# A change to a kernel

A Trainium2 kernel in Tile for eight cores. Each change is traced through the code before it is run; then its result is given, and at the end why.

## The inputs

From the reference program:

~~~python
D_MODEL = 2048
BATCH = 1
SEQ = 512
DEPTH = 1
N_META = 16
EPS = 1e-6
MLA_HEADS = 16
Q_LORA = 512
KV_LORA = 512
QK_NOPE = 128
QK_ROPE = 64
V_HEAD = 128
ROPE_THETA = 10000.0
Q_BLOCK = 128
SSM_WIDTH = 1024
SSM_GROUP = 16
SSM_GROUPS = SSM_WIDTH // SSM_GROUP
SSM_STATE = 64
DT_MIN = 1e-3
DT_MAX = 1e-1
N_BRANCH = 2
D_FF = -(-8 * D_MODEL // (3 * 256)) * 256
OFF_Q = Q_LORA
OFF_KV = OFF_Q + KV_LORA
OFF_KR = OFF_KV + QK_ROPE
OFF_U = OFF_KR + SSM_WIDTH
IN_WIDTH = OFF_U + N_BRANCH * D_MODEL
kernel_name = "hybrid_mla_s5_gated_block"
~~~

## The kernel

This version passes the check below. Parts that the changes do not touch are left out, as marked.

~~~python
import math
import numpy as np
import concourse.bass as bass
from concourse import mybir
AF = mybir.ActivationFunctionType
ALU = mybir.AluOpType
AX = mybir.AxisListType
BF = mybir.dt.bfloat16
HF = mybir.dt.float16
F32 = mybir.dt.float32
ALL = ("core_a", "core_b", "hbm")
GROUPS = [list(range(8))]
D = 2048
T = 528
NT = 512
NM = 16
EPS = 1e-6
OFF_KR = 1024
OFF_U = 1088
OFF_G = 2112
FF = 704
NC = 132
INV2PI = 0.15915494309189535
TWOPI = 6.283185
MAGIC = 12582912.0
NEG = -1.0e30
# ... lines 27 to 48 left out
class Arena:
    def __init__(self, pool, limit):
        self.pool, self.limit, self.used = pool, limit, []
    def __call__(self, name, shape, dtype, life):
# ... lines 53 to 63 left out
        return self.pool.tile(shape, dtype, name=name, tag=name, offset=off)
def _host_tables():
    half = 32
    freqs = (10000.0 ** (-np.arange(half, dtype=np.float32) / half)).astype(np.float32)
    ang = np.arange(T, dtype=np.float32)[:, None] * freqs[None, :]
    c, s = np.cos(ang).T, np.sin(ang).T
    cos = np.concatenate([c, c, c, c], 0)
    sin = np.concatenate([-s, s, -s, s], 0)
    return np.concatenate([cos, sin], 1).astype(np.float16)
ORDERED = {mybir.EngineType.PE, mybir.EngineType.DVE, mybir.EngineType.Activation, mybir.EngineType.Pool}
def kernel(tc, ins, outs):
    with tc.manual_schedule(engines=ORDERED):
        _body(tc, ins, outs)
def _body(tc, ins, outs):
    nc = tc.nc
    out = outs[0]
    V, S, G, PE = nc.vector, nc.scalar, nc.gpsimd, nc.tensor
    pid = nc.partition_id()
    streams = [0]
    def gather(dst, src, pattern="R p f -> S p R f"):
        streams[0] += 1
        with tc.collective(replica_groups=GROUPS, shared_outs=[dst], sems=1, stream=f"s{streams[0] % 4}") as cc:
            (recv,) = cc.sems
            inc = cc.remote_dma_broadcast_einops(dst, src, remote_sem=recv, repeat=pattern)
            cc.wait_inc(recv, inc, acquire=[dst])
    def after(dma, inst):
        tc.add_manual_dep(dma.ins, inst.ins.name,
                          mybir.DependencyInfo(mybir.DependencyClass.Sync, mybir.DependencyReason.DATA), reason="order of loads")
    with tc.sbuf_pool(name="sb", bufs=1) as pool, tc.psum_pool(name="pp", bufs=1) as pp:
        al = Arena(pool, 207 * 1024)
        def P1(name="ps", dtype=F32, w=512):
            return pp.tile([128, w], dtype, tag="ps", bufs=4, name=name)
        def P2(name="ps2"):
            return pp.tile([128, 1024], F32, tag="ps2", bufs=2, name=name)
# ... lines 98 to 102 left out
        V.memset(identf[:], 0.0)
        xm = al("xm", [128, D], BF, (0, 0))
        V.memset(xm[:], 0.0)
        warm = al("warm", [128, 512], BF, (0, 0))
        G.memset(warm[:], 0.0)
# ... lines 108 to 112 left out
        cst = al("cst", [128, 4], F32, (0, 99))
        for i, v in enumerate([EPS, -0.5 * math.log(192.0), 0.25 * TWOPI]):
            V.memset(cst[:, i:i + 1], v)
        c_eps, c_sc, c_q = cst[:, 0:1], cst[:, 1:2], cst[:, 2:3]
        w_in = ins["w_in"]
        xq = [al(f"xq{q}", [128, 4, 512], BF, (0, 0)) for q in range(4)]
        wqkv = [al(f"wqkv{q}", [128, 4, 128], BF, (0, 0)) for q in range(4)]
        def load_x(q):
            nc.sync.dma_start(out=xq[q][:], in_=ins["x"][0, :, 512 * q:512 * q + 512].rearrange("(i p) c -> p i c", p=128))
        def load_w(q):
            nc.sync.dma_start(out=wqkv[q][:], in_=w_in[0, 512 * q:512 * q + 512, bass.ds(pid * 128, 128)].rearrange("(k p) c -> p k c", p=128))
        for f, q in ((load_x, 0), (load_x, 1), (load_w, 0), (load_x, 2), (load_w, 1), (load_x, 3), (load_w, 2), (load_w, 3)):
            f(q)
        ms = al("ms", [128, 256], BF, (0, 0))
        nc.scalar.dma_start(out=ms[:], in_=ins["meta_tokens"][:, :].rearrange("t (s c) -> (t s) c", s=8))
        nc.scalar.dma_start(out=gm[0:16, :], in_=ins["norm_mix"][0, :].rearrange("(k p) -> k p", p=128))
        nc.scalar.dma_start(out=gm[16:20, :], in_=ins["norm_q"][0, :].rearrange("(k p) -> k p", p=128))
        nc.scalar.dma_start(out=gm[20:24, :], in_=ins["norm_kv"][0, :].rearrange("(k p) -> k p", p=128))
        nc.scalar.dma_start(out=xm[0:NM, :], in_=ins["meta_tokens"][:, :])
        S.preload_act_table_set("natural_log_exp_and_others")
        ropetab = nc.inline_tensor(_host_tables(), name="ropetab")
        ropek = al("ropek", [128, 2, 66], HF, (0, 3))
        for a in range(2):
            nc.sync.dma_start(out=ropek[:, a, :], in_=ropetab[:, bass.ds(pid * 66 + a * T, 66)])
        wkr = al("wkr", [128, 16, 64], BF, (0, 2))
        nc.sync.dma_start(out=wkr[:], in_=w_in[0, :, OFF_KR:OFF_U].rearrange("(k p) c -> p k c", p=128))
        L4 = (0, 4)
        lre = al("lre", [128, 4], BF, L4)
        lim = al("lim", [128, 4], BF, L4)
        lst = al("lst", [128, 4], BF, L4)
        for g2 in range(2):
            rows = slice(64 * g2, 64 * g2 + 64)
            nc.sync.dma_start(out=lre[rows, :], in_=ins["ssm_lambda_re"][0].rearrange("(j g) n -> g n j", g=2)[g2])
            nc.sync.dma_start(out=lim[rows, :], in_=ins["ssm_lambda_im"][0].rearrange("(j g) n -> g n j", g=2)[g2])
            nc.sync.dma_start(out=lst[rows, :], in_=ins["ssm_log_step"][0].rearrange("(j g) -> g j", g=2)[g2:g2 + 1].to_broadcast([64, 4]))
        wu = al("wu", [128, 16, 128], BF, (0, 2))
        for z in range(2):
            nc.sync.dma_start(out=wu[:, 8 * z:8 * z + 8], in_=w_in[0, 1024 * z:1024 * z + 1024, bass.ds(pid * 128 + OFF_U, 128)].rearrange("(k p) c -> p k c", p=128))
        wg = al("wg", [128, 2, 16, 256], BF, (0, 4))
        def load_g(b, z):
            return nc.sync.dma_start(out=wg[:, b, 8 * z:8 * z + 8], in_=w_in[0, 1024 * z:1024 * z + 1024, bass.ds(pid * 256 + OFF_G + b * D, 256)].rearrange("(k p) c -> p k c", p=128))
        load_g(0, 0)
        load_g(0, 1)
        wq = al("wq", [128, 4, 384], BF, (0, 3))
        bre = al("bre", [128, 4, 16], BF, L4)
        bim = al("bim", [128, 4, 16], BF, L4)
        cn = [al(f"cn{i}", [128, 2, 64], BF, L4) for i in range(2)]
        dbf = al("dbf", [128, 4], BF, L4)
        rope = al("rope", [128, 2, NT], HF, (0, 3))
        rope_d = lambda: nc.sync.dma_start(out=rope[:], in_=ropetab[:].rearrange("p (a t) -> p a t", a=2)[:, :, NM:T])
        selm = al("selm", [128, 16], F32, (0, 1))
        V.memset(selm[:], 1.0)
        G.affine_select(out=selm[:], in_=selm[:], compare_op=ALU.is_ge, fill=0.0, base=0, pattern=[[-8, 16]], channel_multiplier=1)
        G.affine_select(out=selm[:], in_=selm[:], compare_op=ALU.is_ge, fill=0.0, base=7, pattern=[[8, 16]], channel_multiplier=-1)
# ... lines 167 to 170 left out
        gmb = al("gmb", [128, 16], BF, (0, 2))
# ... lines 172 to 179 left out
        wqg = []
        def lat_mm(k):
            for c in range(2):
                PE.matmul(lat_ps[:, 512 * c:512 * c + 264], lhsT=wqg[k // 4][:, k % 4, :], rhs=xT[:, k, 264 * c:264 * c + 264],
                          start=(k == 0), stop=(k == 15))
        def square(q, i):
            S.activation(junk[:], xq[q][:, i, :], AF.Square, accum_out=ss[:, i, q:q + 1])
        mylat = al("mylat", [128, T + 76], HF, (0, 1))
        G.memset(mylat[:, T + 10:T + 76], 0.0)
        identh = al("identh", [128, 128], HF, (0, 3))
        V.tensor_copy(identh[:], ident[:])
        sst = al("sst", [128, 5], F32, (0, 1))
        V.memset(sst[:], 1.0)
        tri = al("tri", [128, 128], BF, (0, 4))
        Wr = al("Wr", [128, 4, 7, 32], BF, L4)
        Wi = al("Wi", [128, 4, 7, 32], BF, L4)
        ctr = al("ctr", [128, 4, 32], BF, L4)
        cti = al("cti", [128, 4, 32], BF, L4)
        qr = al("qr", [128, 2, NT], HF, (0, 4))
        vv = al("vv", [128, 5, 256], BF, (0, 4))
        pw = al("pw", [128, 8], F32, L4)
        cio = al("cio", [128, NC + 4], F32, L4)
        ioi = al("ioi", [128, NC], mybir.dt.int32, L4)
        G.memset(tri[:], 0.0)
        G.affine_select(out=tri[:], in_=tri[:], compare_op=ALU.is_ge, fill=NEG, base=0,
                        pattern=[[-1, 128]], channel_multiplier=1)
        for t in (ctr, cti):
            G.memset(t[:], 0.0)
        G.memset(vv[:, 0, :], 0.0)
        for i, v in enumerate((1, 2, 3, 4, 3, 2, 1)):
            G.memset(pw[:, i:i + 1], float(v))
        G.iota(ioi[:], pattern=[[1, NC]], base=1, channel_multiplier=0)
        G.tensor_copy(cio[:, 0:NC], ioi[:])
        for k in range(16):
            q, kk = divmod(k, 4)
            tp = P1("tp", BF, 1024)
            for i in range(4):
                PE.transpose(tp[:, 128 * i:128 * i + 128], xq[q][:, i, 128 * kk:128 * kk + 128], ident[:])
            if kk == 0:
                for i in range(4 if q == 3 else 3):
                    square(q, i)
                if q == 0:
                    S.activation(junk[:, 0:256], ms[:], AF.Square, accum_out=ssm[:])
            V.tensor_copy(xT[:, k, NM:T], tp[:, 0:NT])
            if k == 0:
                gps_ = P1("gmps", BF, 1024)
                PE.transpose(gps_[:, 0:128], gm[:], ident[:])
                V.tensor_copy(gmb[:], gps_[:, 0:16])
                V.tensor_copy(gmf[:], gps_[:, 0:24])
                V.tensor_copy(glatf[:], gmf[:, bass.ds(pid + 16, 1)])
            if k == 1:
                tm_ = P1("tpm", BF, 1024)
                for m in range(16):
                    PE.transpose(tm_[:, NM * m:NM * m + NM], xm[:, 128 * m:128 * m + 128], ident[:, 0:NM])
                V.tensor_copy(xT[:, :, 0:NM], tm_[:, 0:256].rearrange("p (k t) -> p k t", k=16))
            if kk == 0:
                t = al(f"wqg{q}", [128, 4, 128], HF, (0, 0))
                (V if q == 3 else G).tensor_tensor(t[:], wqkv[q][:], gmb[:, 4 * q:4 * q + 4].unsqueeze(2).to_broadcast([128, 4, 128]), ALU.mult)
                wqg.append(t)
                if q < 3:
                    G.memset((Wr, Wi, qr)[q][:], 0.0)
            if kk == 1 and q < 3:
                V.scalar_tensor_tensor(junk2[:], xq[q][:, 3, :], 1.0, xq[q][:, 3, :], ALU.mult, ALU.mult, accum_out=ss[:, 3, q:q + 1])
            if k == 12:
# ... lines 244 to 246 left out
            if k == 13:
                V.tensor_reduce(sst[:, 1:5], ss[:], AX.X, ALU.add)
                lnt = al("lnt", [128, 5], F32, (0, 1))
                rbt = al("rbt", [128, 5], F32, (0, 1))
                rb2t = al("rb2t", [128, 5], F32, (0, 3))
                S.activation(lnt[:], sst[:], AF.Ln, bias=c_eps, scale=1.0 / D)
                S.activation(rbt[:], lnt[:], AF.Exp, scale=-0.5)
                S.activation(rb2t[:], lnt[:], AF.Exp, scale=-1.0)
            if k >= 3:
                lat_mm(k - 3)
        lat_mm(13)
        ebm, eb = P1("ebm"), P1("eb")
        PE.matmul(ebm[:, 0:NM], lhsT=rbt[:, 0:1].to_broadcast([128, 128]), rhs=identf[:, 0:NM], start=True, stop=True)
        for i in range(4):
            PE.matmul(eb[:, 128 * i:128 * i + 128], lhsT=rbt[:, i + 1:i + 2].to_broadcast([128, 128]), rhs=identf[:], start=True, stop=True)
        lat_mm(14)
        lat_mm(15)
        def two(ap):
            return ap.rearrange("p (c n) -> p c n", c=2)
        def tiny(name, w=4):
            return al(name, [128, w], F32, L4)
        lr, li, st = tiny("lr"), tiny("li"), tiny("st")
        lrs, ph, kk_, tau, tau4 = tiny("lrs"), tiny("ph"), tiny("kk"), tiny("tau"), tiny("tau4")
        tm, lm, mg = tiny("tm", 28), tiny("lm", 28), tiny("mg", 28)
        cs, rn = tiny("cs", 56), tiny("rn", 56)
        rn4 = tiny("rn4")
        rb = al("rb", [128, T], F32, (1, 4))
        latsq = al("latsq", [128, T], BF, (1, 1))
        latv = two(lat_ps[:])[:, :, 0:264]
        def hT_on(E, k):
            if E is S:
                S.activation(hT[:, k, :], xT[:, k, :], AF.Copy, scale=gmf[:, k:k + 1])
            else:
                V.tensor_scalar(hT[:, k, :], xT[:, k, :], gmf[:, k:k + 1], None, ALU.mult)
        def m7():
            return pw[:, 0:7].unsqueeze(1).to_broadcast([128, 4, 7])
        def v4(ap, b):
            return ap.rearrange("p (j m) -> p j m", j=4)
        def bc(ap, m):
            return ap.unsqueeze(2).to_broadcast([128, 4, m])
        den, t1, t2, nr = tiny("den"), tiny("t1"), tiny("t2"), tiny("nr")
        df = tiny("df")
        chain1 = [
            lambda: V.tensor_copy(lr[:], lre[:]),
            lambda: V.tensor_copy(li[:], lim[:]),
            lambda: V.tensor_tensor(lrs[:], lr[:], st[:], ALU.mult),
            lambda: V.tensor_tensor(ph[:], li[:], st[:], ALU.mult),
            lambda: V.tensor_tensor(v4(lm[:], 7), bc(lrs[:], 7), m7(), ALU.mult),
            lambda: V.tensor_scalar(kk_[:], ph[:], INV2PI, MAGIC, ALU.mult, ALU.add),
        ]
        chain2 = [
            lambda: V.tensor_scalar(kk_[:], kk_[:], MAGIC, None, ALU.subtract),
        ] + [
            (lambda c=c: V.scalar_tensor_tensor(ph[:], kk_[:], -c, ph[:], ALU.mult, ALU.add))
            for c in (6.28125, 1.9340515136718750e-03, 1.2556659146887157e-06)
        ] + [
            lambda: V.tensor_scalar(tau[:], ph[:], INV2PI, None, ALU.mult),
            lambda: V.tensor_scalar(tau4[:], tau[:], 4.0, None, ALU.mult),
            lambda: V.tensor_scalar(rn4[:], tau4[:], MAGIC, None, ALU.add),
            lambda: V.tensor_scalar(rn4[:], rn4[:], MAGIC, None, ALU.subtract),
            lambda: V.tensor_tensor(tau4[:], tau4[:], rn4[:], ALU.subtract),
        ]
        def chain3():
            V.tensor_tensor(v4(tm[:], 7), bc(tau[:], 7), m7(), ALU.mult)
            V.tensor_scalar(cs[:, 0:28], tm[:], 0.25, None, ALU.add)
            V.tensor_copy(cs[:, 28:56], tm[:])
            V.tensor_scalar(rn[:], cs[:], MAGIC, None, ALU.add)
            V.tensor_scalar(rn[:], rn[:], MAGIC, None, ALU.subtract)
            V.tensor_tensor(cs[:], cs[:], rn[:], ALU.subtract)
            V.reciprocal(den[:], den[:])
        def weave(chain, ks):
            ks = list(ks)
            while chain or ks:
                if chain:
                    chain.pop(0)()
                if ks:
                    hT_on(V, ks.pop(0))
        S.activation(st[:], lst[:], AF.Exp)
        hT_on(S, 0)
        hT_on(S, 1)
        S.activation(rb[:, 0:NM], ebm[:, 0:NM], AF.Copy)
        S.activation(rb[:, NM:264], eb[:, 0:248], AF.Copy)
        S.activation(rb[:, 264:T], eb[:, 248:512], AF.Copy)
        S.activation(two(latsq[:]), latv, AF.Square)
        wkg = al("wkg", [128, 16, 128], HF, (1, 2))
        for E, sl in ((V, slice(0, 8)), (G, slice(8, 16))):
            E.tensor_tensor(wkg[:, sl, 0:64], wkr[:, sl], gmb[:, sl].unsqueeze(2).to_broadcast([128, 8, 64]), ALU.mult)
        weave(chain1[:2], [15, 14])
        V.tensor_copy(wkg[:, :, 96:128], wkg[:, :, 0:32])
        G.tensor_copy(wkg[:, :, 64:96], wkg[:, :, 32:64])
        G.tensor_tensor(den[:], lr[:], lr[:], ALU.mult)
        G.tensor_tensor(t1[:], li[:], li[:], ALU.mult)
        G.tensor_tensor(den[:], den[:], t1[:], ALU.add)
        weave(chain1[2:], [13, 12])
        chain2.pop(0)()
        chain2.pop(0)()
        kr_ps = P1("krps")
        u_ps = P2("ups")
        order = [0, 1, 15, 14, 13, 12, 2, 11, 10, 3, 9, 8, 4, 5, 6, 7]
        def u_mm(n):
            k = order[n]
            for c in range(2):
                PE.matmul(u_ps[:, 512 * c:512 * c + 264], lhsT=wu[:, k, :], rhs=hT[:, k, 264 * c:264 * c + 264],
                          start=(n == 0), stop=(n == 15))
        for k in range(16):
            PE.matmul(kr_ps[:, 0:66], lhsT=wkg[:, k, :], rhs=xT[:, k, bass.ds(pid * 66, 66)], start=(k == 0), stop=(k == 15))
            if k % 2 and k < 12:
                u_mm(k // 2)
        ka = al("ka", [64, 66], F32, (1, 3))
        kb = al("kb", [64, 66], F32, (1, 3))
        V.scalar_tensor_tensor(mylat[:, 0:264], lat_ps[:, 0:264], glatf[:, 0:1], rb[:, 0:264], ALU.mult, ALU.mult)
        V.scalar_tensor_tensor(mylat[:, 264:T], lat_ps[:, 512:776], glatf[:, 0:1], rb[:, 264:T], ALU.mult, ALU.mult)
        V.tensor_tensor(ka[:], kr_ps[0:64, 0:66], ropek[0:64, 0, :], ALU.mult)
        V.tensor_tensor(kb[:], kr_ps[64:128, 0:66], ropek[64:128, 1, :], ALU.mult)
        CH = [(0, 128)] + [(NM + 128 * i, NM + 128 * i + 128) for i in range(4)]
        st_ps = P1("stps")
        for c, (a, b) in enumerate(CH):
            PE.matmul(st_ps[:, c:c + 1], lhsT=latsq[:, a:b], rhs=ones[:, 0:1], start=True, stop=True)
        V.tensor_tensor(ka[:], ka[:], kb[:], ALU.add)
        mst = mylat[:, T:T + 10].bitcast(BF).rearrange("p (c z) -> p c z", z=2)
        V.tensor_copy(mst[:, :, 0], st_ps[:, 0:5])
        V.tensor_tensor(mylat[0:64, T + 10:T + 76], ka[:], rb[0:64, bass.ds(pid * 66, 66)], ALU.mult)
        mylat_i = V.tensor_tensor(mst[:, :, 1], st_ps[:, 0:5], mst[:, :, 0], ALU.subtract)
        lat = al("lat", [128, 8, T + 76], HF, (1, 3))
        gather(lat[:], mylat[:])
        S.activation(mg[:], lm[:], AF.Exp)
        for k in range(2, 8):
            hT_on(S, k)
        weave(chain2, [11, 10, 9, 8])
        for n in range(6, 16):
            u_mm(n)
        wqs = al("wqs", [128, 4, 128], BF, (0, 3))
        wqp = al("wqp", [128, 4, 128], BF, (0, 3))
        d = nc.sync.dma_start(out=wq[:], in_=ins["w_q_up"][0].rearrange("(k p) c -> p k c", p=128))
        after(d, mylat_i)
        wkv = al("wkv", [128, 4, 512], BF, (1, 3))
        d = nc.sync.dma_start(out=wkv[:], in_=ins["w_kv_up"][0].rearrange("(k p) c -> p k c", p=128))
        after(d, mylat_i)
        for g2 in range(2):
            rows = slice(64 * g2, 64 * g2 + 64)
            after(nc.sync.dma_start(out=bre[rows], in_=ins["ssm_b_re"][0].rearrange("(j g) n p -> g n j p", g=2)[g2]), mylat_i)
            after(nc.sync.dma_start(out=bim[rows], in_=ins["ssm_b_im"][0].rearrange("(j g) n p -> g n j p", g=2)[g2]), mylat_i)
        for i, n in enumerate(("ssm_c_re", "ssm_c_im")):
            for dup in range(2):
                after(nc.sync.dma_start(out=cn[i][:, dup, :], in_=ins[n][0].rearrange("g p n -> (g p) n")), mylat_i)
        for t in range(4):
            after(nc.sync.dma_start(out=dbf[32 * t:32 * t + 32, :], in_=ins["ssm_d"][0].rearrange("(j g) p -> (g p) j", g=2)), mylat_i)
        after(rope_d(), mylat_i)
        for b, z in ((1, 0), (1, 1)):
            after(load_g(b, z), mylat_i)
        wgu = [al(f"wgu{c}", [128, 4, 2 * FF], BF, ((4, 4, 5, 5)[c], 7)) for c in range(4)]
        def load_ffn(c, dep):
            t = wgu[c]
            rows = slice(512 * c, 512 * c + 512)
            g_, u_ = ins["w_ffn_gate"][0, rows, :], ins["w_ffn_up"][0, rows, :]
            for o, src in ((t[:, :, 0:FF], g_), (t[:, :, FF:FF + 64], u_[:, 640:704]), (t[:, :, FF + 64:2 * FF], u_[:, 0:640])):
                d = nc.sync.dma_start(out=o, in_=src.rearrange("(k p) c -> p k c", p=128))
                after(d, dep)
        krope = al("krope", [128, 8, 66], HF, (2, 4))
        krf = krope[:].rearrange("p r t -> p (r t)")
        uT = al("uT", [128, T], BF, (2, 4))
        U = al("U", [128, 4, NC], BF, (2, 4))
        EC = al("EC", [128, 4 * NC], BF, (1, 4))
        ES = al("ES", [128, 4 * NC], BF, (1, 4))
# ... lines 411 to 414 left out
        def s5_tables():
            V.tensor_tensor(v4(tha[:], NC), tau4[:].unsqueeze(2).to_broadcast([128, 4, NC]),
                            cio[:, 0:NC].unsqueeze(1).to_broadcast([128, 4, NC]), ALU.mult)
            for rr, a in ((rnc, 0.25), (rns, 0.0)):
                V.tensor_scalar(rr[:], tha[:], a, MAGIC, ALU.add, ALU.add)
                V.scalar_tensor_tensor(rr[:], rr[:], MAGIC, tha[:], ALU.subtract, ALU.subtract)
            chain3()
            V.tensor_copy(rho[:], v4(mg[:], 7)[:, :, 3:4].to_broadcast([128, 4, NC]))
            V.memset(rho[:, :, 0:1], 0.0)
        def s5_sin():
            S.activation(EC[:], rnc[:], AF.Sin, scale=-TWOPI, bias=c_q)
            S.activation(ES[:], rns[:], AF.Sin, scale=-TWOPI)
            S.activation(cs[:], cs[:], AF.Sin, scale=TWOPI)
            S.preload_act_table_set("natural_log_exp_and_others")
        ar, ai = tiny("ar", 28), tiny("ai", 28)
        cfr, cfi = tiny("cfr"), tiny("cfi")
        bbr, bbi = al("bbr", [128, 4, 16], F32, L4), al("bbi", [128, 4, 16], F32, L4)
        u1, u2 = al("u1", [128, 4, 16], F32, L4), al("u2", [128, 4, 16], F32, L4)
        u3, u4 = al("u3", [128, 4, 16], F32, L4), al("u4", [128, 4, 16], F32, L4)
        x1, x2 = al("x1", [128, 4, 3, 16], F32, (1, 4)), al("x2", [128, 4, 3, 16], F32, (1, 4))
        x3, x4 = al("x3", [128, 4, 3, 16], F32, (1, 4)), al("x4", [128, 4, 3, 16], F32, (1, 4))
# ... lines 436 to 439 left out
        Mt = al("Mt", [128, 4, 128], BF, (1, 4))
        Wt = al("Wt", [128, 2, 4, 128], BF, (1, 4))
        def s5_b():
            G.tensor_copy(df[:], dbf[:])
            G.tensor_tensor(ar[:], mg[:], cs[:, 0:28], ALU.mult)
            G.tensor_tensor(ai[:], mg[:], cs[:, 28:56], ALU.mult)
            a1r, a1i = v4(ar[:], 7)[:, :, 0], v4(ai[:], 7)[:, :, 0]
            G.tensor_scalar(nr[:], a1r, -1.0, None, ALU.add)
            G.tensor_tensor(t1[:], nr[:], lr[:], ALU.mult)
            G.tensor_tensor(t2[:], a1i, li[:], ALU.mult)
            G.tensor_tensor(cfr[:], t1[:], t2[:], ALU.add)
            G.tensor_tensor(cfr[:], cfr[:], den[:], ALU.mult)
            G.tensor_tensor(t1[:], a1i, lr[:], ALU.mult)
            G.tensor_tensor(t2[:], nr[:], li[:], ALU.mult)
            G.tensor_tensor(cfi[:], t1[:], t2[:], ALU.subtract)
            G.tensor_tensor(cfi[:], cfi[:], den[:], ALU.mult)
            G.tensor_tensor(u1[:], bc(cfr[:], 16), bre[:], ALU.mult)
            G.tensor_tensor(u2[:], bc(cfi[:], 16), bim[:], ALU.mult)
            G.tensor_tensor(u3[:], bc(cfr[:], 16), bim[:], ALU.mult)
            G.tensor_tensor(u4[:], bc(cfi[:], 16), bre[:], ALU.mult)
            G.tensor_tensor(bbr[:], u1[:], u2[:], ALU.subtract)
            G.tensor_tensor(bbi[:], u3[:], u4[:], ALU.add)
            arb = v4(ar[:], 7)[:, :, 4:7].unsqueeze(3).to_broadcast([128, 4, 3, 16])
            aib = v4(ai[:], 7)[:, :, 4:7].unsqueeze(3).to_broadcast([128, 4, 3, 16])
            br3 = bbr[:].unsqueeze(2).to_broadcast([128, 4, 3, 16])
            bi3 = bbi[:].unsqueeze(2).to_broadcast([128, 4, 3, 16])
            G.tensor_tensor(x1[:], arb, br3, ALU.mult)
            G.tensor_tensor(x2[:], aib, bi3, ALU.mult)
            G.tensor_tensor(x3[:], arb, bi3, ALU.mult)
            G.tensor_tensor(x4[:], aib, br3, ALU.mult)
            for g2 in range(2):
                rows, cols = slice(64 * g2, 64 * g2 + 64), slice(16 * g2, 16 * g2 + 16)
                G.tensor_tensor(Wr[rows, :, 0:3, cols], x1[rows], x2[rows], ALU.subtract)
                G.tensor_copy(Wr[rows, :, 3, cols], bbr[rows])
                G.tensor_tensor(Wi[rows, :, 0:3, cols], x3[rows], x4[rows], ALU.add)
                G.tensor_copy(Wi[rows, :, 3, cols], bbi[rows])
        def s5_c():
            arb = v4(ar[:], 7)[:, :, 0:4].unsqueeze(3).to_broadcast([128, 4, 4, 32])
            aib = v4(ai[:], 7)[:, :, 0:4].unsqueeze(3).to_broadcast([128, 4, 4, 32])
            cr4 = ctr[:].unsqueeze(2).to_broadcast([128, 4, 4, 32])
            ci4 = cti[:].unsqueeze(2).to_broadcast([128, 4, 4, 32])
            G.tensor_tensor(y1[:], arb, cr4, ALU.mult)
            G.tensor_tensor(y2[:], aib, ci4, ALU.mult)
            G.tensor_tensor(y3[:], arb, ci4, ALU.mult)
            G.tensor_tensor(y4[:], aib, cr4, ALU.mult)
            G.tensor_tensor(Vr[:], y1[:], y2[:], ALU.add)
            G.tensor_tensor(Vi[:], y3[:], y4[:], ALU.subtract)
        def s5_ct():
            for i, ct in enumerate((ctr, cti)):
                tp = P1("ctp", BF, 1024)
                PE.transpose(tp[:, 0:128], cn[i][:].rearrange("p a n -> p (a n)"), ident[:])
                for g2 in range(2):
                    rows = slice(64 * g2, 64 * g2 + 64)
                    V.tensor_scalar(ct[rows, :, 16 * g2:16 * g2 + 16],
                                    tp[rows, 0:128].rearrange("p (j c) -> p j c", j=4)[:, :, 16 * g2:16 * g2 + 16],
                                    1.0 if i == 0 else -1.0, None, ALU.mult)
        def s5_wt():
            for i, w in enumerate((Wr, Wi)):
                tp = P1("wtp", BF, 1024)
                for j in range(4):
                    PE.transpose(tp[:, 128 * j:128 * j + 128], w[:, j, 0:4, :].rearrange("p i c -> p (i c)"), ident[:])
                S.activation(Wt[:, i].rearrange("p j c -> p (j c)"), tp[:, 0:512], AF.Copy)
        mpsl = []
        def s5_mt_mm():
            mps = P1("mps")
            mpsl.append(mps)
            for j in range(4):
                for t in range(4):
                    o = mps[:, 128 * j + 32 * t:128 * j + 32 * t + 32]
                    PE.matmul(o, lhsT=Wr[:, j, 3 - t:7 - t, :], rhs=ctr[:, j, :], start=True, stop=False)
                    PE.matmul(o, lhsT=Wi[:, j, 3 - t:7 - t, :], rhs=cti[:, j, :], start=False, stop=True)
        def s5_mt():
            mps = mpsl[0]
            for j in range(4):
                V.scalar_tensor_tensor(Mt[:, j, :], ident[:], df[:, j:j + 1], mps[:, 128 * j:128 * j + 128], ALU.mult, ALU.add)
        LS = (3, 4)
# ... lines 516 to 520 left out
        def s5_inject():
            for i, dst in enumerate((wrb, wib)):
                ps = P2("wps2")
                for j in range(4):
                    o = 512 * (j // 2) + NC * (j % 2)
                    PE.matmul(ps[:, o:o + NC], lhsT=Wt[:, i, j, :], rhs=U[:, j, :], start=True, stop=True)
                S.activation(two(dst[:]), two(ps[:])[:, :, 0:264], AF.Copy)
        def scan_a2():
            V.tensor_tensor(wr2[:], sa[:], sb[:], ALU.add)
            V.tensor_tensor(wi2[:], sc[:], sd[:], ALU.subtract)
        def scan_a():
            V.tensor_tensor(sa[:], wrb[:], EC[:], ALU.mult)
            V.tensor_tensor(sb[:], wib[:], ES[:], ALU.mult)
            V.tensor_tensor(sc[:], wib[:], EC[:], ALU.mult)
            V.tensor_tensor(sd[:], wrb[:], ES[:], ALU.mult)
        def scan_b(i):
            rf_ = rho[:].rearrange("p j c -> p (j c)")
            V.tensor_tensor_scan((wrb, wib)[i][:], rf_, (wr2, wi2)[i][:], 0.0, ALU.mult, ALU.add)
        def scan_c():
            V.tensor_tensor(sa[:], wrb[:], EC[:], ALU.mult)
            V.tensor_tensor(sb[:], wib[:], ES[:], ALU.mult)
            V.tensor_tensor(sc[:], wrb[:], ES[:], ALU.mult)
            V.tensor_tensor(sd[:], wib[:], EC[:], ALU.mult)
            V.tensor_tensor(Xr[:].rearrange("p j c -> p (j c)"), sa[:], sb[:], ALU.subtract)
            V.tensor_tensor(Xi[:].rearrange("p j c -> p (j c)"), sc[:], sd[:], ALU.add)
# ... lines 546 to 548 left out
        def s5_y():
            y_ps = P1("yps")
            for j in range(4):
                o = y_ps[:, 128 * j:128 * j + 128]
                PE.matmul(o, lhsT=Mt[:, j, :], rhs=U[:, j, 4:NC], start=True, stop=False)
                PE.matmul(o, lhsT=Vr[:, j].rearrange("p t c -> p (t c)"), rhs=Xr[:, j, 3:NC - 1], start=False, stop=False)
                PE.matmul(o, lhsT=Vi[:, j].rearrange("p t c -> p (t c)"), rhs=Xi[:, j, 3:NC - 1], start=False, stop=True)
            return y_ps
        def s5_out(y_ps):
            S.activation(gy[:], y_ps[:], AF.Gelu_apprx_tanh)
            for j in range(4):
                for t in range(4):
                    E = (G, V, S, V)[t]
                    r = (E.copy if E is S else E.tensor_copy)(yT[32 * j:32 * j + 32, :].rearrange("p (c t) -> p c t", t=4)[:, :, t],
                                      gy[32 * t:32 * t + 32, 128 * j:128 * j + 128])
            gather(yag[:], yT[:])
            return r
# ... lines 566 to 568 left out
        def gate(n):
            bj, part_ = divmod(n, 2)
            b, j = divmod(bj, 2)
            if part_ == 0:
                gate_ps[bj] = P1("gps")
            ps = gate_ps[bj]
            for k in range(8 * part_, 8 * part_ + 8):
                PE.matmul(ps[:], lhsT=wg[:, b, k, 128 * j:128 * j + 128], rhs=hT[:, k, NM:T], start=(k == 0), stop=(k == 15))
        def gate_out(bj):
            gate_n.append(V.tensor_tensor(zg[:, bj, :], gate_ps[bj][:], rb[:, NM:T], ALU.mult))
        rq = al("rq", [128, NT], HF, (3, 3))
# ... lines 580 to 583 left out
        SS = al("SS", [128, 2, 5], F32, (3, 3))
# ... lines 585 to 588 left out
        VT = CH
        def up_q(lhs):
            ps = P1("qps")
            for k in range(4):
                PE.matmul(ps[:], lhsT=lhs(k), rhs=lat[:, k, NM:T], start=(k == 0), stop=(k == 3))
            return ps
# ... lines 595 to 621 left out
        def s5_u():
          for j in range(4):
            for t in range(4):
                (S.copy if t < 3 else G.tensor_copy)(U[32 * t:32 * t + 32, j, :], uT[32 * j:32 * j + 32, :].rearrange("p (c t) -> p c t", t=4)[:, :, t])
# ... lines 626 to 665 left out
        PT = [al(f"PT{h}", [128, 5, NT], BF, (3, 4)) for h in range(2)]
        Pts = {}
        def score(t):
            h, i = divmod(t, 4)
            W = 144 + 128 * i
            nb = i + 2
            sps = P2("sps")
            qsl = slice(128 * i, 128 * i + 128)
            for a, b in [(0, min(W, 512)), (512, W)]:
                if a >= b:
                    continue
                PE.matmul(sps[:, a:b], lhsT=qn[:, h, qsl], rhs=kn[:, h, a:b], start=True, stop=False)
                PE.matmul(sps[:, a:b], lhsT=qr[:, h, qsl], rhs=krf[:, a:b], start=False, stop=False)
                m0 = 16 + 128 * i
                x, y = max(a, m0), b
                PE.matmul(sps[:, x:y], lhsT=ident[:], rhs=tri[:, x - m0:y - m0], start=False, stop=True)
            Pt = al(f"P{t}", [128, W], BF, (3, 4))
            mx = al(f"mx{h}{i}", [128, 1], F32, (3, 4))
            V.tensor_reduce(mx[:], sps[:, 0:W], AX.X, ALU.max, negate=True)
            sm = al(f"sm{h}{i}", [128, 1], F32, (3, 4))
            S.activation(Pt[:, 0:W], sps[:, 0:W], AF.Exp, bias=mx[:, 0:1], accum_out=sm[:, 0:1])
            Pts[t] = (Pt, sm, W)
        def norm(t):
            Pt, sm, W = Pts[t]
            V.reciprocal(sm[:], sm[:])
            return V.tensor_scalar(Pt[:, 0:W], Pt[:, 0:W], sm[:, 0:1], None, ALU.mult)
        def trans(t, E="S"):
            h, i = divmod(t, 4)
            nb = i + 2
            tp = P1("ptp", BF, 1024)
            for b in range(nb):
                a, z = CH[b]
                PE.transpose(tp[:, 128 * b:128 * b + 128], Pts[t][0][:, a:z], ident[:])
            dst = PT[h][:, 0:nb, 128 * i:128 * i + 128]
            src = tp[:, 0:nb * 128].rearrange("p (b q) -> p b q", b=nb)
            if E == "S":
                S.activation(dst, src, AF.Copy)
            else:
                V.tensor_copy(dst, src)
        def pv(h):
            ops = P1("ops")
            for b in range(5):
                q0 = 128 * max(b - 1, 0)
                PE.matmul(ops[:, q0:NT], lhsT=vv[:, b, 128 * h:128 * h + 128], rhs=PT[h][:, b, q0:NT], start=(b == 0), stop=(b == 4))
            mine = al(f"attnm{h}", [128, NT], BF, (3, 4))
            r = S.activation(mine[:], ops[:], AF.Copy)
            gather(attn[h][:], mine[:])
            return r
# ... lines 714 to 739 left out
        scan_a()
        trans(0)
        trans(1)
        score(2)
        score(3)
# ... lines 745 to 747 left out
        norm(3)
        gate_out(1)
        load_ffn(0, gate_n[0])
        load_ffn(1, gate_n[0])
        scan_b(0)
        scan_b(1)
        trans(2)
        trans(3)
        s5_mt_mm()
        score(4)
        pv(0)
        score(5)
        gate(4)
        norm(4)
        norm(5)
        scan_c()
        trans(4)
        trans(5)
        score(6)
        score(7)
        s5_mt()
        gate(5)
        gate_out(2)
        norm(6)
        norm(7)
        y_ps = s5_y()
        s5_out(y_ps)
        trans(6)
        trans(7)
        pv(1)
        gate(6)
        gate(7)
        gate_out(3)
        tz = al("tz", [128, 4, NT], BF, (5, 5))
        tz_i = S.activation(tz[:], zg[:], AF.Tanh, scale=0.5)
        V.tensor_scalar(tz[:, 0:2, :], tz[:, 0:2, :], 0.5, 0.5, ALU.mult, ALU.add)
        V.tensor_scalar(tz[:, 2:4, :], tz[:, 2:4, :], 0.25, 0.25, ALU.mult, ALU.add)
        HT = NT // 2
        def ht(s):
            return slice(HT * s, HT * s + HT)
        def jj(ap):
            return ap.rearrange("p (j t) -> p j t", j=2)
        mix = [al(f"mix{s}", [128, 8, 2, HT], BF, (5, 6)) for s in range(2)]
        def proj(s):
# ... lines 792 to 856 left out
        def rstd2(s):
            rps = P1("rps")
            for a in range(2):
                PE.matmul(rps[:, 0:HT], lhsT=ones[0:8, :], rhs=part2[s][:, HT * a:HT * a + HT], start=(a == 0), stop=(a == 1))
            S.activation(rff[s][:], rps[:, 0:HT], AF.Ln, bias=c_eps, scale=1.0 / D)
            S.activation(rff[s][:], rff[s][:], AF.Exp, scale=-0.5)
# ... lines 863 to 873 left out
        def ffmm(ps, c, s, width=128):
            for r in range(8):
                for j in range(2):
                    k = 2 * r + j
                    PE.matmul(ps, lhsT=wgu[k // 4][:, k % 4, c:c + 128], rhs=h2ag[s][:, r, j, :], start=(k == 0), stop=(k == 15))
# ... lines 879 to 886 left out
        SLOT = {0: ("a", 0), 1: ("a", 1), 2: ("b", 0), 3: ("b", 1), 4: ("c", 0)}
# ... lines 888 to 917 left out
        def merge5(s):
            t, m = ffag[(5, s)]
            for two_ in range(2):
                G.tensor_copy(m[64 * two_:64 * two_ + 64], t[:].rearrange("p (r two) t -> p two r t", two=2)[:, two_])
# ... lines 922 to 995 left out
~~~

## The check

Each version is built for the chip and then run in the instruction-level simulator with its race detector on. The run must end, and the outputs must be finite and agree with the reference within bounds. A version can fail by a data race, a semaphore race, a deadlock, NaN or inf, wrong values, a read of memory that it has not written, or a refusal by the build. The simulator fills memory that was never written with NaN and refuses most reads of bytes that still belong to an earlier tile. Tile gives a tile its slot at its first write; tiles of one tag take their slots in the order in which the code first writes them, while other ready work may be reordered; a deadlock over slots is found when the kernel is built. The race detector takes semaphore waits and drains, with what follows from them, as order. Queue order serves between TensorE's matmuls and transposes, except in the row-tile case below; on another engine it does not order a compute instruction's write after an earlier compute instruction's read, whatever the distance. It also counts as data races, when nothing orders them, two engines on one PSUM bank and 32-partition quadrant, reads included; two matmuls from different row tiles of one tiling mode into one bank and quadrant; and two Pool instructions in which different Q7 cores both read or both write the same 16 partitions, the cores being counted from each operand's start partition. A wait on an engine's compute instruction covers its earlier compute instructions. Most reads of SBUF or PSUM bytes last written under another tensor's name are refused, padding included.

## Change 1, to the kernel above

~~~diff
--- before.py
+++ after.py
@@ -121,21 +121,16 @@
             nc.sync.dma_start(out=xq[q][:], in_=ins["x"][0, :, 512 * q:512 * q + 512].rearrange("(i p) c -> p i c", p=128))
         def load_w(q):
             nc.sync.dma_start(out=wqkv[q][:], in_=w_in[0, 512 * q:512 * q + 512, bass.ds(pid * 128, 128)].rearrange("(k p) c -> p k c", p=128))
-        for f, q in ((load_x, 0), (load_x, 1), (load_w, 0), (load_x, 2), (load_w, 1), (load_x, 3), (load_w, 2), (load_w, 3)):
+        for f, q in ((load_x, 0), (load_x, 1), (load_w, 0), (load_w, 1), (load_x, 2), (load_x, 3), (load_w, 2), (load_w, 3)):
             f(q)
-        ms = al("ms", [128, 256], BF, (0, 0))
-        nc.scalar.dma_start(out=ms[:], in_=ins["meta_tokens"][:, :].rearrange("t (s c) -> (t s) c", s=8))
+        nc.scalar.dma_start(out=xm[0:NM, :], in_=ins["meta_tokens"][:, :])
         nc.scalar.dma_start(out=gm[0:16, :], in_=ins["norm_mix"][0, :].rearrange("(k p) -> k p", p=128))
         nc.scalar.dma_start(out=gm[16:20, :], in_=ins["norm_q"][0, :].rearrange("(k p) -> k p", p=128))
         nc.scalar.dma_start(out=gm[20:24, :], in_=ins["norm_kv"][0, :].rearrange("(k p) -> k p", p=128))
-        nc.scalar.dma_start(out=xm[0:NM, :], in_=ins["meta_tokens"][:, :])
+        ms = al("ms", [128, 256], BF, (0, 0))
+        nc.scalar.dma_start(out=ms[:], in_=ins["meta_tokens"][:, :].rearrange("t (s c) -> (t s) c", s=8))
         S.preload_act_table_set("natural_log_exp_and_others")
         ropetab = nc.inline_tensor(_host_tables(), name="ropetab")
-        ropek = al("ropek", [128, 2, 66], HF, (0, 3))
-        for a in range(2):
-            nc.sync.dma_start(out=ropek[:, a, :], in_=ropetab[:, bass.ds(pid * 66 + a * T, 66)])
-        wkr = al("wkr", [128, 16, 64], BF, (0, 2))
-        nc.sync.dma_start(out=wkr[:], in_=w_in[0, :, OFF_KR:OFF_U].rearrange("(k p) c -> p k c", p=128))
         L4 = (0, 4)
         lre = al("lre", [128, 4], BF, L4)
         lim = al("lim", [128, 4], BF, L4)
@@ -145,6 +140,11 @@
             nc.sync.dma_start(out=lre[rows, :], in_=ins["ssm_lambda_re"][0].rearrange("(j g) n -> g n j", g=2)[g2])
             nc.sync.dma_start(out=lim[rows, :], in_=ins["ssm_lambda_im"][0].rearrange("(j g) n -> g n j", g=2)[g2])
             nc.sync.dma_start(out=lst[rows, :], in_=ins["ssm_log_step"][0].rearrange("(j g) -> g j", g=2)[g2:g2 + 1].to_broadcast([64, 4]))
+        ropek = al("ropek", [128, 2, 66], HF, (0, 3))
+        for a in range(2):
+            nc.sync.dma_start(out=ropek[:, a, :], in_=ropetab[:, bass.ds(pid * 66 + a * T, 66)])
+        wkr = al("wkr", [128, 16, 64], BF, (0, 2))
+        nc.sync.dma_start(out=wkr[:], in_=w_in[0, :, OFF_KR:OFF_U].rearrange("(k p) c -> p k c", p=128))
         wu = al("wu", [128, 16, 128], BF, (0, 2))
         for z in range(2):
             nc.sync.dma_start(out=wu[:, 8 * z:8 * z + 8], in_=w_in[0, 1024 * z:1024 * z + 1024, bass.ds(pid * 128 + OFF_U, 128)].rearrange("(k p) c -> p k c", p=128))
@@ -200,12 +200,63 @@
         pw = al("pw", [128, 8], F32, L4)
         cio = al("cio", [128, NC + 4], F32, L4)
         ioi = al("ioi", [128, NC], mybir.dt.int32, L4)
+        def two(ap):
+            return ap.rearrange("p (c n) -> p c n", c=2)
+        def tiny(name, w=4):
+            return al(name, [128, w], F32, L4)
+        lr, li, st = tiny("lr"), tiny("li"), tiny("st")
+        lrs, ph, kk_, tau, tau4 = tiny("lrs"), tiny("ph"), tiny("kk"), tiny("tau"), tiny("tau4")
+        tm, lm, mg = tiny("tm", 28), tiny("lm", 28), tiny("mg", 28)
+        cs, rn = tiny("cs", 56), tiny("rn", 56)
+        rn4 = tiny("rn4")
+        rb = al("rb", [128, T], F32, (1, 4))
+        latsq = al("latsq", [128, T], BF, (1, 1))
+        def v4(ap, b):
+            return ap.rearrange("p (j m) -> p j m", j=4)
+        def bc(ap, m):
+            return ap.unsqueeze(2).to_broadcast([128, 4, m])
+        den, t1, t2, nr = tiny("den"), tiny("t1"), tiny("t2"), tiny("nr")
+        df = tiny("df")
+        def scale_w(q):
+            t = al(f"wqg{q}", [128, 4, 128], HF, (0, 0))
+            (V if q == 3 else G).tensor_tensor(t[:], wqkv[q][:], gmb[:, 4 * q:4 * q + 4].unsqueeze(2).to_broadcast([128, 4, 128]), ALU.mult)
+            wqg.append(t)
+        def s5_chain():
+            m7 = pw[:, 0:7].unsqueeze(1).to_broadcast([128, 4, 7])
+            S.activation(st[:], lst[:], AF.Exp)
+            G.tensor_copy(lr[:], lre[:])
+            G.tensor_copy(li[:], lim[:])
+            G.tensor_tensor(ph[:], li[:], st[:], ALU.mult)
+            G.tensor_tensor(lrs[:], lr[:], st[:], ALU.mult)
+            G.tensor_scalar(kk_[:], ph[:], INV2PI, MAGIC, ALU.mult, ALU.add)
+            G.tensor_tensor(v4(lm[:], 7), bc(lrs[:], 7), m7, ALU.mult)
+            G.tensor_scalar(kk_[:], kk_[:], MAGIC, None, ALU.subtract)
+            for c in (6.28125, 1.9340515136718750e-03, 1.2556659146887157e-06):
+                G.tensor_scalar(t1[:], kk_[:], -c, None, ALU.mult)
+                G.tensor_tensor(ph[:], t1[:], ph[:], ALU.add)
+            G.tensor_scalar(tau[:], ph[:], INV2PI, None, ALU.mult)
+            G.tensor_scalar(tau4[:], tau[:], 4.0, None, ALU.mult)
+            G.tensor_tensor(v4(tm[:], 7), bc(tau[:], 7), m7, ALU.mult)
+            G.tensor_scalar(rn4[:], tau4[:], MAGIC, None, ALU.add)
+            G.tensor_scalar(cs[:, 0:28], tm[:], 0.25, None, ALU.add)
+            G.tensor_scalar(rn4[:], rn4[:], MAGIC, None, ALU.subtract)
+            G.tensor_copy(cs[:, 28:56], tm[:])
+            G.tensor_tensor(tau4[:], tau4[:], rn4[:], ALU.subtract)
+            G.tensor_scalar(rn[:], cs[:], MAGIC, None, ALU.add)
+            G.tensor_scalar(rn[:], rn[:], MAGIC, None, ALU.subtract)
+            G.tensor_tensor(cs[:], cs[:], rn[:], ALU.subtract)
+            G.tensor_tensor(den[:], lr[:], lr[:], ALU.mult)
+            G.tensor_tensor(t1[:], li[:], li[:], ALU.mult)
+            G.tensor_tensor(den[:], den[:], t1[:], ALU.add)
+            G.memset(qr[:], 0.0)
         G.memset(tri[:], 0.0)
         G.affine_select(out=tri[:], in_=tri[:], compare_op=ALU.is_ge, fill=NEG, base=0,
                         pattern=[[-1, 128]], channel_multiplier=1)
         for t in (ctr, cti):
             G.memset(t[:], 0.0)
         G.memset(vv[:, 0, :], 0.0)
+        for t in (Wr, Wi):
+            G.memset(t[:], 0.0)
         for i, v in enumerate((1, 2, 3, 4, 3, 2, 1)):
             G.memset(pw[:, i:i + 1], float(v))
         G.iota(ioi[:], pattern=[[1, NC]], base=1, channel_multiplier=0)
@@ -221,7 +272,7 @@
                 if q == 0:
                     S.activation(junk[:, 0:256], ms[:], AF.Square, accum_out=ssm[:])
             V.tensor_copy(xT[:, k, NM:T], tp[:, 0:NT])
-            if k == 0:
+            if k == 1:
                 gps_ = P1("gmps", BF, 1024)
                 PE.transpose(gps_[:, 0:128], gm[:], ident[:])
                 V.tensor_copy(gmb[:], gps_[:, 0:16])
@@ -232,12 +283,12 @@
                 for m in range(16):
                     PE.transpose(tm_[:, NM * m:NM * m + NM], xm[:, 128 * m:128 * m + 128], ident[:, 0:NM])
                 V.tensor_copy(xT[:, :, 0:NM], tm_[:, 0:256].rearrange("p (k t) -> p k t", k=16))
-            if kk == 0:
-                t = al(f"wqg{q}", [128, 4, 128], HF, (0, 0))
-                (V if q == 3 else G).tensor_tensor(t[:], wqkv[q][:], gmb[:, 4 * q:4 * q + 4].unsqueeze(2).to_broadcast([128, 4, 128]), ALU.mult)
-                wqg.append(t)
-                if q < 3:
-                    G.memset((Wr, Wi, qr)[q][:], 0.0)
+            if kk == 0 and q:
+                scale_w(q)
+            if k == 1:
+                scale_w(0)
+            if k == 9:
+                s5_chain()
             if kk == 1 and q < 3:
                 V.scalar_tensor_tensor(junk2[:], xq[q][:, 3, :], 1.0, xq[q][:, 3, :], ALU.mult, ALU.mult, accum_out=ss[:, 3, q:q + 1])
             if k == 12:
@@ -261,67 +312,12 @@
             PE.matmul(eb[:, 128 * i:128 * i + 128], lhsT=rbt[:, i + 1:i + 2].to_broadcast([128, 128]), rhs=identf[:], start=True, stop=True)
         lat_mm(14)
         lat_mm(15)
-        def two(ap):
-            return ap.rearrange("p (c n) -> p c n", c=2)
-        def tiny(name, w=4):
-            return al(name, [128, w], F32, L4)
-        lr, li, st = tiny("lr"), tiny("li"), tiny("st")
-        lrs, ph, kk_, tau, tau4 = tiny("lrs"), tiny("ph"), tiny("kk"), tiny("tau"), tiny("tau4")
-        tm, lm, mg = tiny("tm", 28), tiny("lm", 28), tiny("mg", 28)
-        cs, rn = tiny("cs", 56), tiny("rn", 56)
-        rn4 = tiny("rn4")
-        rb = al("rb", [128, T], F32, (1, 4))
-        latsq = al("latsq", [128, T], BF, (1, 1))
         latv = two(lat_ps[:])[:, :, 0:264]
         def hT_on(E, k):
             if E is S:
                 S.activation(hT[:, k, :], xT[:, k, :], AF.Copy, scale=gmf[:, k:k + 1])
             else:
                 V.tensor_scalar(hT[:, k, :], xT[:, k, :], gmf[:, k:k + 1], None, ALU.mult)
-        def m7():
-            return pw[:, 0:7].unsqueeze(1).to_broadcast([128, 4, 7])
-        def v4(ap, b):
-            return ap.rearrange("p (j m) -> p j m", j=4)
-        def bc(ap, m):
-            return ap.unsqueeze(2).to_broadcast([128, 4, m])
-        den, t1, t2, nr = tiny("den"), tiny("t1"), tiny("t2"), tiny("nr")
-        df = tiny("df")
-        chain1 = [
-            lambda: V.tensor_copy(lr[:], lre[:]),
-            lambda: V.tensor_copy(li[:], lim[:]),
-            lambda: V.tensor_tensor(lrs[:], lr[:], st[:], ALU.mult),
-            lambda: V.tensor_tensor(ph[:], li[:], st[:], ALU.mult),
-            lambda: V.tensor_tensor(v4(lm[:], 7), bc(lrs[:], 7), m7(), ALU.mult),
-            lambda: V.tensor_scalar(kk_[:], ph[:], INV2PI, MAGIC, ALU.mult, ALU.add),
-        ]
-        chain2 = [
-            lambda: V.tensor_scalar(kk_[:], kk_[:], MAGIC, None, ALU.subtract),
-        ] + [
-            (lambda c=c: V.scalar_tensor_tensor(ph[:], kk_[:], -c, ph[:], ALU.mult, ALU.add))
-            for c in (6.28125, 1.9340515136718750e-03, 1.2556659146887157e-06)
-        ] + [
-            lambda: V.tensor_scalar(tau[:], ph[:], INV2PI, None, ALU.mult),
-            lambda: V.tensor_scalar(tau4[:], tau[:], 4.0, None, ALU.mult),
-            lambda: V.tensor_scalar(rn4[:], tau4[:], MAGIC, None, ALU.add),
-            lambda: V.tensor_scalar(rn4[:], rn4[:], MAGIC, None, ALU.subtract),
-            lambda: V.tensor_tensor(tau4[:], tau4[:], rn4[:], ALU.subtract),
-        ]
-        def chain3():
-            V.tensor_tensor(v4(tm[:], 7), bc(tau[:], 7), m7(), ALU.mult)
-            V.tensor_scalar(cs[:, 0:28], tm[:], 0.25, None, ALU.add)
-            V.tensor_copy(cs[:, 28:56], tm[:])
-            V.tensor_scalar(rn[:], cs[:], MAGIC, None, ALU.add)
-            V.tensor_scalar(rn[:], rn[:], MAGIC, None, ALU.subtract)
-            V.tensor_tensor(cs[:], cs[:], rn[:], ALU.subtract)
-            V.reciprocal(den[:], den[:])
-        def weave(chain, ks):
-            ks = list(ks)
-            while chain or ks:
-                if chain:
-                    chain.pop(0)()
-                if ks:
-                    hT_on(V, ks.pop(0))
-        S.activation(st[:], lst[:], AF.Exp)
         hT_on(S, 0)
         hT_on(S, 1)
         S.activation(rb[:, 0:NM], ebm[:, 0:NM], AF.Copy)
@@ -329,20 +325,14 @@
         S.activation(rb[:, 264:T], eb[:, 248:512], AF.Copy)
         S.activation(two(latsq[:]), latv, AF.Square)
         wkg = al("wkg", [128, 16, 128], HF, (1, 2))
-        for E, sl in ((V, slice(0, 8)), (G, slice(8, 16))):
-            E.tensor_tensor(wkg[:, sl, 0:64], wkr[:, sl], gmb[:, sl].unsqueeze(2).to_broadcast([128, 8, 64]), ALU.mult)
-        weave(chain1[:2], [15, 14])
+        V.tensor_tensor(wkg[:, :, 0:64], wkr[:], gmb[:].unsqueeze(2).to_broadcast([128, 16, 64]), ALU.mult)
         V.tensor_copy(wkg[:, :, 96:128], wkg[:, :, 0:32])
-        G.tensor_copy(wkg[:, :, 64:96], wkg[:, :, 32:64])
-        G.tensor_tensor(den[:], lr[:], lr[:], ALU.mult)
-        G.tensor_tensor(t1[:], li[:], li[:], ALU.mult)
-        G.tensor_tensor(den[:], den[:], t1[:], ALU.add)
-        weave(chain1[2:], [13, 12])
-        chain2.pop(0)()
-        chain2.pop(0)()
+        V.tensor_copy(wkg[:, :, 64:96], wkg[:, :, 32:64])
+        for k in (15, 14, 13):
+            hT_on(V, k)
         kr_ps = P1("krps")
         u_ps = P2("ups")
-        order = [0, 1, 15, 14, 13, 12, 2, 11, 10, 3, 9, 8, 4, 5, 6, 7]
+        order = [0, 1, 15, 14, 13, 12, 2, 11, 10, 3, 4, 5, 9, 8, 6, 7]
         def u_mm(n):
             k = order[n]
             for c in range(2):
@@ -356,6 +346,8 @@
         kb = al("kb", [64, 66], F32, (1, 3))
         V.scalar_tensor_tensor(mylat[:, 0:264], lat_ps[:, 0:264], glatf[:, 0:1], rb[:, 0:264], ALU.mult, ALU.mult)
         V.scalar_tensor_tensor(mylat[:, 264:T], lat_ps[:, 512:776], glatf[:, 0:1], rb[:, 264:T], ALU.mult, ALU.mult)
+        for k in (12, 11, 10):
+            hT_on(V, k)
         V.tensor_tensor(ka[:], kr_ps[0:64, 0:66], ropek[0:64, 0, :], ALU.mult)
         V.tensor_tensor(kb[:], kr_ps[64:128, 0:66], ropek[64:128, 1, :], ALU.mult)
         CH = [(0, 128)] + [(NM + 128 * i, NM + 128 * i + 128) for i in range(4)]
@@ -372,20 +364,21 @@
         S.activation(mg[:], lm[:], AF.Exp)
         for k in range(2, 8):
             hT_on(S, k)
-        weave(chain2, [11, 10, 9, 8])
+        hT_on(V, 9)
+        hT_on(V, 8)
         for n in range(6, 16):
             u_mm(n)
         wqs = al("wqs", [128, 4, 128], BF, (0, 3))
         wqp = al("wqp", [128, 4, 128], BF, (0, 3))
+        for g2 in range(2):
+            rows = slice(64 * g2, 64 * g2 + 64)
+            after(nc.sync.dma_start(out=bre[rows], in_=ins["ssm_b_re"][0].rearrange("(j g) n p -> g n j p", g=2)[g2]), mylat_i)
+            after(nc.sync.dma_start(out=bim[rows], in_=ins["ssm_b_im"][0].rearrange("(j g) n p -> g n j p", g=2)[g2]), mylat_i)
         d = nc.sync.dma_start(out=wq[:], in_=ins["w_q_up"][0].rearrange("(k p) c -> p k c", p=128))
         after(d, mylat_i)
         wkv = al("wkv", [128, 4, 512], BF, (1, 3))
         d = nc.sync.dma_start(out=wkv[:], in_=ins["w_kv_up"][0].rearrange("(k p) c -> p k c", p=128))
         after(d, mylat_i)
-        for g2 in range(2):
-            rows = slice(64 * g2, 64 * g2 + 64)
-            after(nc.sync.dma_start(out=bre[rows], in_=ins["ssm_b_re"][0].rearrange("(j g) n p -> g n j p", g=2)[g2]), mylat_i)
-            after(nc.sync.dma_start(out=bim[rows], in_=ins["ssm_b_im"][0].rearrange("(j g) n p -> g n j p", g=2)[g2]), mylat_i)
         for i, n in enumerate(("ssm_c_re", "ssm_c_im")):
             for dup in range(2):
                 after(nc.sync.dma_start(out=cn[i][:, dup, :], in_=ins[n][0].rearrange("g p n -> (g p) n")), mylat_i)
@@ -418,13 +411,13 @@
             for rr, a in ((rnc, 0.25), (rns, 0.0)):
                 V.tensor_scalar(rr[:], tha[:], a, MAGIC, ALU.add, ALU.add)
                 V.scalar_tensor_tensor(rr[:], rr[:], MAGIC, tha[:], ALU.subtract, ALU.subtract)
-            chain3()
             V.tensor_copy(rho[:], v4(mg[:], 7)[:, :, 3:4].to_broadcast([128, 4, NC]))
             V.memset(rho[:, :, 0:1], 0.0)
+            V.reciprocal(den[:], den[:])
         def s5_sin():
+            S.activation(cs[:], cs[:], AF.Sin, scale=TWOPI)
             S.activation(EC[:], rnc[:], AF.Sin, scale=-TWOPI, bias=c_q)
             S.activation(ES[:], rns[:], AF.Sin, scale=-TWOPI)
-            S.activation(cs[:], cs[:], AF.Sin, scale=TWOPI)
             S.preload_act_table_set("natural_log_exp_and_others")
         ar, ai = tiny("ar", 28), tiny("ai", 28)
         cfr, cfi = tiny("cfr"), tiny("cfi")
@@ -440,7 +433,6 @@
         Mt = al("Mt", [128, 4, 128], BF, (1, 4))
         Wt = al("Wt", [128, 2, 4, 128], BF, (1, 4))
         def s5_b():
-            G.tensor_copy(df[:], dbf[:])
             G.tensor_tensor(ar[:], mg[:], cs[:, 0:28], ALU.mult)
             G.tensor_tensor(ai[:], mg[:], cs[:, 28:56], ALU.mult)
             a1r, a1i = v4(ar[:], 7)[:, :, 0], v4(ai[:], 7)[:, :, 0]
@@ -478,6 +470,7 @@
             aib = v4(ai[:], 7)[:, :, 0:4].unsqueeze(3).to_broadcast([128, 4, 4, 32])
             cr4 = ctr[:].unsqueeze(2).to_broadcast([128, 4, 4, 32])
             ci4 = cti[:].unsqueeze(2).to_broadcast([128, 4, 4, 32])
+            G.tensor_copy(df[:], dbf[:])
             G.tensor_tensor(y1[:], arb, cr4, ALU.mult)
             G.tensor_tensor(y2[:], aib, ci4, ALU.mult)
             G.tensor_tensor(y3[:], arb, ci4, ALU.mult)
@@ -754,6 +747,7 @@
         trans(2)
         trans(3)
         s5_mt_mm()
+        s5_mt()
         score(4)
         pv(0)
         score(5)
@@ -765,15 +759,14 @@
         trans(5)
         score(6)
         score(7)
-        s5_mt()
         gate(5)
-        gate_out(2)
         norm(6)
         norm(7)
+        gate_out(2)
+        trans(6)
+        trans(7)
         y_ps = s5_y()
         s5_out(y_ps)
-        trans(6)
-        trans(7)
         pv(1)
         gate(6)
         gate(7)
~~~

### Trace

1. The hunks in order.
   - Loads: `load_w(1)` now precedes `load_x(2)`; `xm` precedes the `gm` rows and `ms` on the scalar queue; `ropek` and `wkr` follow the lambda loads on the sync queue.
   - `two`, `tiny`, `v4`, `bc` and the tiny tiles, with `rb` and `latsq`, are defined earlier. `scale_w` and `s5_chain` are new, and the `Wr`/`Wi` memsets move before the loop.
   - In the k loop, the `gm` transpose moves from k = 0 to k = 1, `scale_w(0)` runs at k = 1, `scale_w(1..3)` at kk = 0, and `s5_chain()` at k = 9.
   - `chain1`, `chain2`, `chain3` and `weave` go. `wkg` is built wholly on VectorE. `hT` blocks 15, 14, 13 are written before the `kr_ps` loop, and 12, 11, 10 after the two `mylat` products. `order` changes from its eleventh entry on.
   - `hT_on(V, 9)` and `hT_on(V, 8)` follow the gather; the `bre`/`bim` loads precede `wq`/`wkv`.
   - `reciprocal(den)` and the Sin calls are reordered, and the `df` copy moves from `s5_b` to `s5_c`.
   - `s5_mt()` runs right after `s5_mt_mm()`; `gate_out(2)`, `trans(6)`, `trans(7)` and `s5_y` are reordered.

2. Loads. The destinations of `xq`, `wqkv`, `xm`, `gm`, `ms`, `ropek` and `wkr` are distinct tiles with the same shapes and sources as before. `V.memset(xm[:], 0.0)` is still traced before the DMA into `xm[0:NM, :]`, so that write keeps its dependency. Each consumer (`square`, the transposes, `scale_w`, `wkg`) is traced after its load. Nothing changes but timing.

3. The k loop, first trips. Is `gmb` read before it is written?
   - k = 0: `kk == 0 and q` is false with q = 0, so no scaling takes place.
   - k = 1: `V.tensor_copy(gmb[:], gps_[:, 0:16])` is traced, then `xT[:, :, 0:NM]`, then `scale_w(0)`.
   - k = 3: `lat_mm(0)` reads `wqg[0]`, appended at k = 1, and `xT[:, 0, 0:264]`, filled by k = 1.
   - k = 4: `scale_w(1)` appends index 1, first used by `lat_mm(4)` at k = 7. k = 8 and k = 12 append 2 and 3 likewise; `lat_mm(12)` comes at k = 15.
   - The list order is 0, 1, 2, 3, so the indices agree. Trip k = 1 takes three P1 tiles (`tp`, `gmps`, `tpm`), each read by VectorE copies in that trip, against four slots.

4. `s5_chain` at k = 9. Does every operand have a writer?
   - `st` comes from `lst` (DMA), `lr` and `li` from `lre` and `lim` (DMA), and `pw[:, 0:7]` from seven GpSimd memsets before the loop. `lm` needs `lrs` and `pw`; `tm` needs `tau`; `cs` is written in columns 0:28 and 28:56 before `rn` reads it whole.
   - The old step `ph = kk*(-c) + ph` becomes `t1 = kk*(-c)` and `ph = t1 + ph`, the same product and sum.
   - All operands are in SBUF, so the Trainium skill's PSUM page, which bars GpSimd from PSUM, is not offended. Every operand spans partitions 0 to 127, so core k reads only what core k wrote.
   - `t1` is later reused for `li*li`, after its last read on the same engine, with Tile tracking the dependency. `qr` is zeroed here, far ahead of any printed score read.
   - The removed `chain3` also held `V.reciprocal(den[:], den[:])`; it is now in `s5_tables`, so it still runs once. No writer is lost.

5. `wkg`. VectorE writes columns 0:64 from `wkr` and `gmb`, then 96:128 from 0:32 and 64:96 from 32:64. All 128 columns are written before `PE.matmul(kr_ps[:, 0:66], lhsT=wkg[:, k, :], ...)`. That closes.

6. `hT` blocks against `u_mm`. Question: is each block written, in traced order, before the matmul that reads it?
   - Writes traced before the `kr_ps` loop: `hT_on(S, 0)`, `hT_on(S, 1)`, and `for k in (15, 14, 13): hT_on(V, k)`. The set is {0, 1, 15, 14, 13}.
   - In the loop, `if k % 2 and k < 12: u_mm(k // 2)` fires at k = 1, 3, 5, 7, 9, 11, so n = 0, 1, 2, 3, 4, 5.
   - `order = [0, 1, 15, 14, 13, 12, 2, ...]` gives blocks 0, 1, 15, 14, 13 and then 12.
   - At k = 11, `u_mm(5)` issues two matmuls with `rhs=hT[:, 12, 264 * c:264 * c + 264]`. The only printed writer of block 12 is `for k in (12, 11, 10): hT_on(V, k)`, traced after the loop and after both `mylat` products.
   - Before the change, `weave(chain1[2:], [13, 12])` wrote block 12 ahead of the loop. That write has moved behind its reader.

7. Could the order of execution rescue it? Tile derives dependencies from the access history as instructions are traced. A read traced first makes the later write wait for it (write after read); it never makes the read wait. `tc.manual_schedule(engines=ORDERED)` names PE and VectorE, and the matmul has no edge to the `hT_on(V, 12)` write. The write is held until the matmul is done, so this is no race: on every schedule the matmul sees block 12 before its value exists.

8. Could block 12 hold something already? The allocation of `hT` lies in unprinted lines. No printed line before the loop writes block 12, and the pre-change code wrote each block once through `hT_on`. The bytes are therefore never written, NaN in the simulator, or leftovers of an earlier tile. Either way `u_ps` accumulates `wu[:, 12, :]` against them and all its columns are spoiled.

9. Remaining `u_mm` calls. n = 6 to 15 read 2, 11, 10, 3, 4, 5, 9, 8, 6, 7. These run after `hT_on(S, 2..7)`, the VectorE writes of 12, 11, 10 and those of 9 and 8. The list is a permutation of 0 to 15, with `start` at n = 0 and `stop` at n = 15. Only n = 5 is misplaced.

10. `df` and `s5_mt`. `s5_mt` reads `df[:, j:j + 1]`, now written in `s5_c`. The calls of `s5_b` and `s5_c` are in left-out lines, so whether `s5_c` precedes the moved `s5_mt()` cannot be shown. `mps` is freed sooner than before, which loosens the P1 slots.

11. Tail order. `gate_out(2)` reads `gate_ps[2]`, completed by `gate(5)`. `trans(6)` and `trans(7)` follow `norm(6)` and `norm(7)`. `s5_y` needs `Mt`, now written earlier, and `Xr`/`Xi` from `scan_c()`, which still precedes it. `bre`/`bim` keep their `after(..., mylat_i)` edges. These close.

12. Weighing. The early read of `hT[:, 12, :]` by `u_mm(5)` is certain on every schedule and comes early in the kernel, in the projection phase; the `df` question comes later and is only possible. NaN spreading through `u_ps` would be the consequence of that read, so the fault is best named by its cause. The forecast is failure by a read of memory not yet written, at the second operand of `u_mm(5)`.

Verdict before the run: it reads memory that it has not written, or goes out of bounds (chance of passing: 3 in 100).

### Result

The version read memory that it had not written, or went out of bounds.

~~~text
concourse.bass_interp.WorkerFailure: Worker process crashed during simulation: 1 (exit code 1), 2 (exit code 1), 3 (exit code 1), 4 (exit code 1), 5 (exit code 1), 6 (exit code 1), 7 (exit code 1), 8 (exit code 1)
Worker 1 raised RuntimeError: Attempt to read data for sbuf tensor hT_196 (id: 41) accessed memory that's potentially conflicting with
- xq3_134 (line 64, id: 16)
(The other workers' errors are in this exception's `raised`, and on stderr.)
~~~

## Trying a fix

Step 6 found it: `u_mm(5)` reads `hT` block 12 before `hT_on(V, 12)`. In the message `hT_196` is the tensor read, and its bytes still belong to `xq3_134`. The repair supplies block 12 before the `kr_ps` loop; moving that one write keeps the new `order`.

~~~diff
--- before.py
+++ after.py
@@ -329,5 +329,5 @@
         V.tensor_copy(wkg[:, :, 96:128], wkg[:, :, 0:32])
         V.tensor_copy(wkg[:, :, 64:96], wkg[:, :, 32:64])
-        for k in (15, 14, 13):
+        for k in (15, 14, 13, 12):
             hT_on(V, k)
         kr_ps = P1("krps")
@@ -347,5 +347,5 @@
         V.scalar_tensor_tensor(mylat[:, 0:264], lat_ps[:, 0:264], glatf[:, 0:1], rb[:, 0:264], ALU.mult, ALU.mult)
         V.scalar_tensor_tensor(mylat[:, 264:T], lat_ps[:, 512:776], glatf[:, 0:1], rb[:, 264:T], ALU.mult, ALU.mult)
-        for k in (12, 11, 10):
+        for k in (11, 10):
             hT_on(V, k)
         V.tensor_tensor(ka[:], kr_ps[0:64, 0:66], ropek[0:64, 0, :], ALU.mult)
~~~

All six blocks that `u_mm(0)` to `u_mm(5)` read, namely 0, 1, 15, 14, 13 and 12, are now written before the loop, and the other ten before their matmuls. No tile is added. The remaining risk is `df`: no call of `s5_c` is printed between `norm(3)` and `s5_y()`, which needs `Vr`, so the call likely stands in the left-out lines before `s5_mt()`. A hidden fault in the moved GpSimd chain is possible but less likely. Chance of passing: 88 in 100.

The patched version passed the check.

The run confirms that writing `hT` block 12 ahead of the `kr_ps` loop lets the version pass; it was not run on a chip. The patch cures the fault by tracing the write of block 12 before its reader again, and adds no wait beyond that data dependency. It gives up the placement of block 12 behind the `mylat` products. The forecast's place for the `s5_c` call is an inference about left-out lines, marked "likely".

## Why change 1 failed

The deciding rule is the language's: dependencies follow the access history in traced order, so an earlier read waits for no later write. The life `(0, 0)` of `xq3` lets another tile take its bytes.

A chip would be harmed too (not run): by the code, `u_ps` would accumulate `wu[:, 12, :]` against old bytes in place of block 12.

The trace in hindsight. The forecast was right. Step 6 decided it by running `k // 2` against `order`; step 7 closed the way out through scheduling. Step 8 left open never-written bytes or an earlier tile's leftovers; the message settles it as leftovers. Step 12's "memory not yet written" is narrower than that: the bytes had been written, under another tile's name. Step 8's "Either way `u_ps` accumulates" and step 12's spreading NaN did not come about in the simulator: it refused the read, so nothing was accumulated from it.

Step 8's "the pre-change code wrote each block once through `hT_on`" holds on recount: 0 and 1, 15 and 14, 13 and 12, 2 to 7, 11 to 8.

Step 10's doubt about `df` rested on left-out calls. The patched version leaves `s5_mt()` and the `df` copy alone and passes, so that move does no harm under the check.

To carry over. When an edit moves producers of a multi-block tile past a loop that consumes blocks through an order list, or changes that list, run the loop's index through the list to its last trip and check that each block read is written in earlier traced code.
